# A change to a kernel

A Trainium2 kernel in raw Bass. Each change is traced through the code before it is run; then its result is given, and at the end why.

## The inputs

From the reference program:

~~~python
D_MODEL = 1024
BATCH = 1
SEQ = 256
DEPTH = 1
HEAD_DIM = 64
N_Q_HEADS = D_MODEL // HEAD_DIM
N_KV_HEADS = N_Q_HEADS // 4
Q_PER_KV = N_Q_HEADS // N_KV_HEADS
ATTN_WIDTH = N_Q_HEADS * HEAD_DIM
KV_WIDTH = N_KV_HEADS * HEAD_DIM
WINDOW = 128
ATTN_BLOCK = 128
ROPE_THETA = 10000.0
CONV_WIDTH = D_MODEL
CONV_KERNEL = 3
N_BRANCH = 2
IN_WIDTH = ATTN_WIDTH + 2 * KV_WIDTH + 3 * CONV_WIDTH + N_BRANCH * D_MODEL
N_EXPERTS = 32
TOP_K = 4
D_FF = D_MODEL
SWIGLU_LIMIT = 7.0
SWIGLU_ALPHA = 1.702
MOE_BLOCK = 128
RMS_EPS = 1e-5
kernel_name = "hybrid_swa_shortconv_moe_block"
_drawn_inputs = setup_inputs
def setup_inputs(seed: int = 0) -> dict:
    key = jax.random.key(seed)
    ks = jax.random.split(key, 20)
    f32 = jnp.float32
    nrm = lambda k, shape, s: jax.random.normal(k, shape, f32) * s
    L = DEPTH
    return {
        "x": nrm(ks[0], (BATCH, SEQ, D_MODEL), 1.0),
        "g_mix": 1.0 + nrm(ks[1], (L, D_MODEL), 0.02),
        "w_in": nrm(ks[2], (L, D_MODEL, IN_WIDTH), D_MODEL ** -0.5),
        "b_in": nrm(ks[3], (L, IN_WIDTH), 0.02),
        "sinks": nrm(ks[4], (L, N_Q_HEADS), 0.5),
        "w_conv": nrm(ks[5], (L, CONV_KERNEL, CONV_WIDTH), CONV_KERNEL ** -0.5),
        "w_attn_o": nrm(ks[6], (L, ATTN_WIDTH, D_MODEL), ATTN_WIDTH ** -0.5),
        "w_conv_o": nrm(ks[7], (L, CONV_WIDTH, D_MODEL), CONV_WIDTH ** -0.5),
        "w_out": nrm(ks[8], (L, D_MODEL, D_MODEL), D_MODEL ** -0.5),
        "g_ffn": 1.0 + nrm(ks[9], (L, D_MODEL), 0.02),
        "w_router": nrm(ks[10], (L, D_MODEL, N_EXPERTS), D_MODEL ** -0.5),
        "b_router": nrm(ks[11], (L, N_EXPERTS), 0.01),
        "w_gate": nrm(ks[12], (L, N_EXPERTS, D_MODEL, D_FF), D_MODEL ** -0.5),
        "b_gate": nrm(ks[13], (L, N_EXPERTS, D_FF), 0.02),
        "w_up": nrm(ks[14], (L, N_EXPERTS, D_MODEL, D_FF), D_MODEL ** -0.5),
        "b_up": nrm(ks[15], (L, N_EXPERTS, D_FF), 0.02),
        "w_down": nrm(ks[16], (L, N_EXPERTS, D_FF, D_MODEL), D_FF ** -0.5),
        "b_down": nrm(ks[17], (L, N_EXPERTS, D_MODEL), 0.02),
        "g_final": 1.0 + nrm(ks[18], (D_MODEL,), 0.02),
    }
def setup_inputs(seed=0):
    import zlib
    import numpy as np
    out = dict(_drawn_inputs(seed))
    spreads = {}
    factors = {'sinks': 4.911, 'b_gate': 6.776, 'b_up': 8.0, 'b_down': 6.53, 'g_final': 2.902}
    for name, (base, spread) in spreads.items():
        noise = np.random.default_rng([zlib.crc32(name.encode()), seed]).standard_normal(out[name].shape)
        drawn = base * np.exp(spread * noise) if base else spread * noise
        out[name] = __import__('jax').numpy.asarray(drawn.astype(out[name].dtype))
    for name, factor in factors.items():
        out[name] = (out[name] * factor).astype(out[name].dtype)
    return out
~~~

## The kernel

This version passes the check below. Parts that the changes do not touch are left out, as marked.

~~~python
from contextlib import ExitStack
import concourse.bass as bass
import numpy as np
from concourse import mybir
F32 = mybir.dt.float32
F32R = mybir.dt.float32r
BF16 = mybir.dt.bfloat16
I32 = mybir.dt.int32
U32 = mybir.dt.uint32
ALU = mybir.AluOpType
ACT = mybir.ActivationFunctionType
AX = mybir.AxisListType
P = 128
D = 1024
KB = D // P
T = 256
TT = T // P
HD = 64
NQ = D // HD
NKV = NQ // 4
NE = 32
TOPK = 4
EPS = 1e-5
LIMIT, ALPHA = 7.0, 1.702
CW = 64
CAP = 64
NJ = T * TOPK // CAP - 1
NK = T // CAP - 1
NEVER = 999.0
MASKED = -3.0e38
PW = 256
BQ = D // 4
NIN = 6 * NKV + 2
NP1 = NIN + 12
RING1 = 3
RUN = 4
RUNS = KB // RUN
RING = 40 // RUN
AREAS = RUN // 2
PHYS = [5, 2, 9, 3, 4, 1, 0, 6, 7, 8]
EARLY = 5
EP = 3 * RUNS
UNROLL = 5
MID = NE // UNROLL // 2
HALVED = (EP, RING, RING + 1, NE * EP - 4, NE * EP - 3, NE * EP - 2, NE * EP - 1)
SSQ0 = 2 + 2 * NKV
RSTD0 = 3
WARM, KEEP_WARM = 4, 2
PAIRS = ((4, 5), (0, 1), (2, 3))
Q_BANKS, C_BANKS = (2, 3), (0, 6)
assert EP * UNROLL % RING == 0 and NE % UNROLL == 2
C_ID, C_COL, C_FIRST = 0, 128, 136
C_TRI, C_ONE = 136, 264
C_IOTA, C_UP = 392, 456
C_SPENT = 520
C_SEL, C_M0, C_M1 = 520, 552, 680
C_COS, C_SIN = 936, 1192
C_W = C_SPENT + D
# ... lines 59 to 68 left out
    half = HD // 2
# ... lines 70 to 79 left out
    def __init__(self, eng, sem):
        self.eng, self.sem, self.n, self.base = eng, sem, 0, 0
    def link(self, ins):
        ins.then_inc(self.sem, 1)
        self.n += 1
        self.eng.wait_ge(self.sem, self.base + self.n)
    def begin_loop(self, i, per_turn):
        self.at, self.per_turn, self.before = self.n, per_turn, self.base
        self.base = self.before + i * per_turn
    def end_loop(self, turns):
        assert self.n - self.at == self.per_turn, (self.n - self.at, self.per_turn)
        self.base = self.before
        self.n = self.at + self.per_turn * turns
def hybrid_block(nc, A, out):
    ctx = ExitStack()
    with ctx:
        def sb(name, shape, dt=F32):
            return ctx.enter_context(nc.sbuf_tensor(name, shape, dt))
        def sem(name):
            return ctx.enter_context(nc.semaphore(name))
# ... lines 100 to 102 left out
        xres = sb("xres", [P, TT, D])
# ... lines 104 to 108 left out
        g2k = sb("g2k", [P, KB])
        work_at = -(-nc.sbuf_base // 32) * 32
        work = sb("work", [P, 5120])
# ... lines 112 to 124 left out
        psum = ctx.enter_context(nc.psum_tensor("psum", [P, 8, 512], F32))
        def slot(s):
            return ring[:, s // AREAS, (s % AREAS) * KB * PW:(s % AREAS + 1) * KB * PW]
        def parts(name, at, shape):
            return nc.alloc_sbuf_tensor_at(name, shape, F32R, offset=at)
        def at_slot(s):
            return ring_at + s * KB * PW * 4
# ... lines 132 to 148 left out
        V = ph1[:, 512:1024].rearrange("p (a c) -> p a c", a=TT)
# ... lines 150 to 161 left out
        S = work[:, 256:512]
        xe = work[:, 512:1024].rearrange("p (k c) -> p k c", k=KB)
        gm = work[:, 1024:1536]
        sg = work[:, 1536:2048]
        uc = work[:, 2048:2560]
        act = work[:, 2560:3072]
        act_runs = act.rearrange("p (h i r) -> p h i r", i=P, r=RUN)
        aT = work[:, 3072:3584].rearrange("p (k c) -> p k c", k=KB)
        aT_last = work[:, 4096:4608].rearrange("p (k c) -> p k c", k=KB)
        bdn = cst[0:NE, C_SPENT:C_SPENT + D]
        bias = work[:, 0:2 * BQ].rearrange("p (m c) -> p m c", m=2)
        bcut = nc.alloc_sbuf_tensor_at("bcut", [P, 3, 2, BQ], BF16, offset=work_at + 4 * 512)
        ysb = work[:, 3584:4096]
        ysq = work[:, 1024:3072].rearrange("p (b n) -> p b n", b=2 * TT)
        guarded = sb("guarded", [P, TT, TOPK + NE])
        lg = guarded[:, :, TOPK:TOPK + NE]
# ... lines 178 to 184 left out
        Gr = work[:, 4712:4840].rearrange("p (t c) -> p t c", t=TT)
# ... lines 186 to 193 left out
        ident, tri, ones = cst[:, C_ID:C_ID + P], cst[:, C_TRI:C_TRI + P], cst[:, C_ONE:C_ONE + P]
# ... lines 195 to 204 left out
        picked, pick_ready = sem("picked"), sem("pick_ready")
# ... lines 206 to 222 left out
        scores_ready, max_ready, p_ready, exp_ready = (sem("scores_ready"), sem("max_ready"), sem("p_ready"),
                                                       sem("exp_ready"))
        pT_turned, pT_ready, o_ready = sem("pT_turned"), sem("pT_ready"), sem("o_ready")
        branch_read, merged_ready, x1_ready = sem("branch_read"), sem("merged_ready"), sem("x1_ready")
        x1_turned, xT_ready, logits_ready = sem("x1_turned"), sem("xT_ready"), sem("logits_ready")
        x1_first, x1_first_turned, xT_first = sem("x1_first"), sem("x1_first_turned"), sem("xT_first")
        Gr_ready, half_gathered = sem("Gr_ready"), sem("half_gathered")
        shifted_ready, topexp_ready, M_ready, ranks_ready = (sem("shifted_ready"), sem("topexp_ready"),
                                                             sem("M_ready"), sem("ranks_ready"))
        nov_ready, wgt_ready, wT_turned, wT_ready = (sem("nov_ready"), sem("wgt_ready"), sem("wT_turned"),
                                                     sem("wT_ready"))
        Gw_ready, gathered, xe_ready, xe_half = sem("Gw_ready"), sem("gathered"), sem("xe_ready"), sem("xe_half")
        gmin_ready, sig_ready, act_ready = sem("gmin_ready"), sem("sig_ready"), sem("act_ready")
# ... lines 236 to 241 left out
        def pieces(w):
            return w.rearrange("(k p) n -> p k n", p=P)
# ... lines 244 to 246 left out
        KCOL, VCOL = D // PW, D // PW + 1
        first = (D + 512) // PW
        CB, CC, CX, GA, GC = (first + 4 * n for n in range(5))
        body_cols = [0, CC, CX, CB, GA, GC]
        def phys(r):
            return PHYS[r]
        def out_bank(i, t):
            n = NIN + 2 * NKV + i
            return n % 3 if t == 0 else {0: 5, NKV - 1: (n + 1) % 3}.get(i, n % 3)
        block = ctx.enter_context(nc.Block())
        @block.sync
        def _(sp):
            def load1(s, src):
                sp.dma_start(slot(s).rearrange("p (k n) -> p k n", k=KB), src).then_inc(piece_full[s], 16)
            for t in range(TT):
                sp.dma_start(xres[:, t, :], A["x"][0, t * P:(t + 1) * P, :]).then_inc(x_in[t], 16)
            load1(0, w_in[:, :, KCOL * PW:(KCOL + 1) * PW])
            load1(1, w_in[:, :, VCOL * PW:(VCOL + 1) * PW])
# ... lines 265 to 269 left out
            sp.dma_start(brt[:, :], A["b_router"][0:1, :].partition_broadcast(P)).then_inc(small_in, 16)
            sp.dma_start(g2k[:, :], A["g_ffn"][0].rearrange("(p k) -> p k", k=KB)).then_inc(small_in, 16)
            def load_run(e, p, r):
                s = phys(p % RING)
                src = experts[r // RUNS][bass.ds(e, 1), :, r % RUNS, :, :]
                sp.dma_start(ring[:, s, :], src.rearrange("a p r n -> p (a r n)")).then_inc(slot_full[s], 16)
            def load_halves(e, p, r, wait):
                s = phys(p % RING)
                src = experts[r // RUNS][e:e + 1, :, r % RUNS, :, :]
                for h, at in enumerate((slice(0, RUN // 2), slice(RUN // 2, RUN))):
                    wait(h)
                    sp.dma_start(ring[:, s, h * RUN * D // 2:(h + 1) * RUN * D // 2],
                                 src[:, :, at, :].rearrange("a p r n -> p (a r n)"),
                                 ).then_inc((half_full[HALVED.index(p)], slot_full[s])[h], 16)
            def slot_split(n):
                sp.wait_ge(wL0_ready, n + (1 - RING1))
                sp.wait_ge(wL1_ready, n + (1 - RING1))
# ... lines 287 to 291 left out
            def place_bias(part):
                if part < 2:
                    sp.wait_ge(bias_cut, part + 1)
                else:
                    sp.wait_ge(bias_rest, 2)
                for quarter in range(4):
                    sp.dma_start(bias3[(2 - part) * NE:(3 - part) * NE, :, quarter * BQ:(quarter + 1) * BQ],
                                 bcut[quarter:P:4, part, :, :]).then_inc(bias_out, 16)
# ... lines 300 to 332 left out
            def load_expert(e, c, wait):
                for r in range(EP):
                    if isinstance(e, int) and e * EP + r in HALVED:
                        load_halves(e, e * EP + r, r, lambda h: wait(r, h))
                    elif wait(r, phys((c * EP + r) % RING)):
                        load_run(e, c * EP + r, r)
# ... lines 339 to 389 left out
        def _(pe):
            def bank(b, lo=0, n=512):
                return psum[:, b, lo:lo + n]
# ... lines 393 to 422 left out
                def block(t, ks, within=None):
                    for k, x, w in [(k, x, wH) for k in ks for x in (low, high)] + [(k, high, wL) for k in ks]:
                        if w is wL and k == ks[0]:
                            if t == 0:
                                pe.wait_ge(wL0_ready, n + 1)
                                pe.wait_ge(wL1_ready, n + 1)
                            if within is not None:
                                within()
                        mm = pe.matmul(bank(b[t], t * PW, PW).rearrange("p (m n) -> p m n", m=2),
                                       x[:, k, t * P:(t + 1) * P], w[:, par, :, k, :],
                                       start=(k == 0 and x is low), stop=(k == KB - 1 and w is wL))
                    return mm
# ... lines 435 to 448 left out
            def turn_normed(done):
                for t in range(TT):
                    pe.wait_ge(normed_ready, t + 1)
                    for k in range(KB):
                        tr = pe.transpose(bank(3 + k // 2, (k % 2) * T + t * P, P), normed[:, t, k * P:(k + 1) * P], ident)
                        if t == TT - 1 and k % 2:
                            tr.then_inc(done, 1)
# ... lines 456 to 482 left out
            with pe.Fori(0, NKV) as i:
# ... lines 484 to 519 left out
                for kb in range(2):
                    for h in range(2):
                        mm = pe.matmul(o[64 * h:64 * h + 64, :, 1, :], vcur[:, kb, :],
                                       pT[:, 4 + 4 * h + kb:4 + 4 * h + kb + 3:2, :], start=(kb == 0), stop=(kb == 1),
                                       tile_position=(0, 64 * h))
                mm.then_inc(o_ready, 1)
                pe.wait_ge(z_ready, i + 1)
                pe.wait_ge(gates_ready, i * 2 + 2)
# ... lines 528 to 541 left out
            def turn_rows(i, t):
                for k in range(2):
                    at = i * PW + k * P
                    tr = pe.transpose(bank(3 + i % 3, k * T + t * P, P), xres[:, t, at:at + P], ident)
                return tr
            def turn_x1(i):
                pe.wait_ge(x1_ready, i + 1)
                for t in range(TT):
                    tr = turn_rows(i, t)
                tr.then_inc(x1_turned, 1)
            def route_rows(i, t):
                for k in range(2 * i, 2 * i + 2):
                    mm = pe.matmul(bank(7 - t, 0, NE), xT[:, k, t * P:(t + 1) * P], wr[:, k, :],
                                   start=(k == 0), stop=(k == KB - 1))
                return mm
            def route(i):
                pe.wait_ge(xT_ready, i + 1)
                for t in range(TT):
                    route_rows(i, t)
            def last_rows_first():
                pe.wait_ge(x1_first, 1)
                pe.wait_ge(xT_ready, 1)
                turn_rows(NKV - 1, 0).then_inc(x1_first_turned, 1)
                pe.wait_ge(xT_ready, NKV - 1)
                route_rows(NKV - 2, 0)
            pe.wait_ge(merged_ready, NKV - 1)
            for i in range(NKV):
                if i == 3:
                    pe.wait_ge(x1_ready, 1)
                project((out_bank(i, 0), out_bank(i, 1)), n, n % 2, (mH, mL), None if i == 0 else lambda: turn_x1(i - 1),
                        (lambda: pe.wait_ge(merged_ready, NKV)) if i == 0 else None,
                        last_rows_first if i == NKV - 1 else None)
                n += 1
# ... lines 575 to 583 left out
            def residual(t, h):
                pe.matmul(bank(2 * t + h), ident, xres[:, t, h * 512:(h + 1) * 512], start=True, stop=False,
                          skip_group_check=True)
# ... lines 587 to 589 left out
            one16, tr16 = tri16[:, P:2 * P], tri16[:, 0:P]
            pe.matmul(bank(7, 64, NE), tr16, Mb[:, 0, :], start=True, stop=True)
            pe.matmul(bank(7, 96, NE), one16, Mb[:, 0, :], start=True, stop=False)
            pe.matmul(bank(7, 96, NE), tr16, Mb[:, 1, :], start=False, stop=True)
            pe.matmul(bank(7, 128, NE), one16, Mb[:, 0, :], start=True, stop=False)
            pe.matmul(bank(7, 128, NE), one16, Mb[:, 1, :], start=False, stop=True).then_inc(ranks_ready, 1)
            def gather(nth, halves=range(RUNS), banks=(6, 6)):
                pe.wait_ge(Gr_ready, nth + 1)
                for h in halves:
                    for k in range(RUN * h, RUN * h + RUN):
                        for t in range(TT):
                            mm = pe.matmul(bank(banks[h], k * CW, CW), xres[:, t, :].rearrange("p (i k) -> p i k", k=KB)[:, :, k],
                                           Gr[:, t, :], start=(t == 0), stop=(t == TT - 1))
                    if banks[0] != banks[1] and h == 0:
                        mm.then_inc(half_gathered, 1)
                if RUNS - 1 in halves:
                    mm.then_inc(gathered, 1)
            def wide(b, src, first_p, uses, bias_of, base=None, between=None):
                if bias_of is not None:
                    for h in range(2):
                        pe.matmul(psum[64 * h:64 * h + 64, b, :], chosen[:, :], bias3[:, bias_of, h * 512:(h + 1) * 512],
                                  start=True, stop=False, tile_position=(0, 64 * h))
                for run in range(RUNS):
                    p = first_p + run
                    s = phys(p % RING)
                    if run and between is not None:
                        between()
                    halved = base is not None and base + p in HALVED
                    if base == 0 and p == 1:
                        pe.wait_ge(xe_ready, 1)
                    if halved:
                        pe.wait_ge(half_full[HALVED.index(base + p)], 16)
                    else:
                        pe.wait_ge(slot_full[s], uses(p))
                    w = ring[:, s, :].rearrange("p (k n) -> p k n", k=RUN)
                    for k2 in range(RUN):
                        if halved and k2 == RUN // 2:
                            pe.wait_ge(slot_full[s], uses(p))
                        k = RUN * run + k2
                        for h in range(2):
                            mm = pe.matmul(psum[64 * h:64 * h + 64, b, :], src[:, k, :], w[:, k2, h * 512:(h + 1) * 512],
                                           start=(bias_of is None and k == 0), stop=(k == KB - 1),
                                           tile_position=(0, 64 * h))
                        if base == 0 and p in (0, 1) and k2 == RUN // 2 - 1:
                            mm.then_inc(half_used, 1)
                    mm.then_inc(weights_used, 1)
            def scatter(nth, chunk):
                pe.wait_ge(ysb_ready, chunk)
                pe.wait_ge(S_ready, chunk)
                for t in range(TT):
                    for h in range(2):
                        pe.matmul(bank(2 * t + h), S[64 * h:64 * h + 64, t * P:(t + 1) * P],
                                  ysb[64 * h:64 * h + 64, :], start=False, stop=False, skip_group_check=True,
                                  tile_position=(64 * h, 0)).then_inc(scattered, 1)
            def turn_weights(j):
                pe.wait_ge(Gw_ready, j + 1)
                for t in range(TT):
                    tr = pe.transpose(bank(4, t * P, P), Gw[:, t, :, :].rearrange("p h c -> p (h c)"), ident)
                tr.then_inc(S_turned, 1)
            def turn_act(j):
                pe.wait_ge(act_ready, j + 1)
                for b in range(4):
                    tr = pe.transpose(bank(5, b * P, P), act_runs[:, b // RUN, :, b % RUN], ident)
                tr.then_inc(act_turned, 1)
            def turn_wgt():
                pe.wait_ge(wgt_ready, 1)
                for t in range(TT):
                    tr = pe.transpose(bank(6, t * P, P)[0:NE], wgt[:, t, 0:NE], ident)
                tr.then_inc(wT_turned, 1)
            def spread_down_bias():
                pe.wait_ge(bdn_in, 16)
                for t in range(TT):
                    for h in range(2):
                        pe.matmul(bank(2 * t + h), wT[:, t * P:(t + 1) * P], bdn[:, h * 512:(h + 1) * 512], start=False,
                                  stop=False, skip_group_check=True).then_inc(scattered, 1)
            def at(j, n):
                return isinstance(j, int) and j == n
            def expert(j, c, uses):
                base = (j - c) * EP if isinstance(j, int) else None
                if at(j, 0):
                    pe.wait_ge(xe_half, 1)
                else:
                    pe.wait_ge(xe_ready, j + 1)
                pe.wait_ge(picked, j + 1)
                if not at(j, 0):
# ... lines 675 to 678 left out
                if at(j, 1):
                    residual(0, 1)
                    residual(1, 1)
                wide(5, xe, c * EP + RUNS, uses, 1, base)
                if at(j, 0):
                    pe.wait_ge(wT_ready, 1)
                    gather(j + 1, range(1))
                else:
                    scatter(j, j)
                if at(j, MID * UNROLL + 1):
                    spread_down_bias()
                turn_act(j)
                turn_weights(j)
                if not at(j, 0):
                    gather(j + 1, range(1))
                pe.wait_ge(aT_ready, j + 1)
                if not at(j, 0):
                    pe.wait_ge(ysb_ready, j)
                wide(7, aT, c * EP + 2 * RUNS, uses, None, base, lambda: gather(j + 1, range(1, RUNS)))
            gather(0, banks=(6, 5))
            pe.wait_ge(bias_out, 16 * 12)
            def uses_in(it):
                return lambda p: it * (16 * UNROLL * EP // RING) + 16 * (p // RING + 1)
            def group(it):
                for c in range(UNROLL):
                    expert(it * UNROLL + c, c, uses_in(it))
            def last_pair():
                a, b, base, uses = NE - 2, NE - 1, (NE - 2) * EP, uses_in(NE // UNROLL)
                pe.wait_ge(xe_ready, a + 1)
                pe.wait_ge(picked, a + 1)
                pe.wait_ge(S_ready, a)
                wide(4, xe, 0, uses, 0, base)
                wide(5, xe, RUNS, uses, 1, base)
                gather(b)
                scatter(a, a)
                turn_act(a)
                turn_weights(a)
                pe.wait_ge(xe_ready, b + 1)
                pe.wait_ge(picked, b + 1)
                pe.wait_ge(S_ready, b)
# ... lines 719 to 721 left out
                def turn_last():
                    turn_act(b)
                    turn_weights(b)
# ... lines 725 to 738 left out
            with pe.If(nov > 0):
                pe.wait_ge(xe_ready, NE)
                for t in range(TT):
                    pe.transpose(psum[0:NE, 6, t * P:(t + 1) * P], pos[:, t, 0:NE], ident)
                for t in range(TT):
                    mm = pe.matmul(psum[0:NE, 6, 256:257], Mf[:, t, :], cst[:, C_ONE:C_ONE + 1], start=(t == 0),
                                   stop=(t == TT - 1))
                mm.then_inc(ov_pe, 1)
                pe.wait_ge(ov_dve, 1)
                pe.matmul(psum[0:NE, 6, 300:301], tri[0:NE, 0:NE], ovn, start=True, stop=True).then_inc(ov_pe, 1)
# ... lines 749 to 752 left out
                for t in range(TT):
                    pe.matmul(bank(6, 352 + (2 + t) * NJ, NJ), posT[:, t * P:(t + 1) * P], ovE, start=True, stop=False)
                    mm = pe.matmul(bank(6, 352 + (2 + t) * NJ, NJ), ones[0:NE, :], ovK, start=False, stop=True)
                mm.then_inc(ov_pe, 1)
                with pe.Fori(0, nov) as j:
                    def uses(p):
                        return j * 16 + 16 * ((NE * EP - 1 - p) // RING + 2)
                    gather(j + NE)
                    pe.wait_ge(xe_ready, j + (NE + 1))
                    pe.wait_ge(picked, j + (NE + 1))
                    wide(4, xe, 0, uses, 0)
                    wide(5, xe, RUNS, uses, 1)
                    turn_act(j + NE)
                    turn_weights(j + NE)
                    pe.wait_ge(aT_ready, j + (NE + 1))
# ... lines 768 to 770 left out
        def _(act_e):
# ... lines 772 to 776 left out
            def square_sums(col):
                for t in range(TT):
                    nc.scalar.activation(normed[:, t, :], xres[:, t, :], ACT.Square,
                                         accum_out=small[:, col + t:col + t + 1]).then_inc(ssq_ready, 1)
            def split_high(n, s, uses, par, fresh=False, rise=1):
                act_e.wait_ge(piece_full[s], uses)
                for m in range(2):
                    if not fresh:
                        act_e.wait_ge(blocks_done, n * 2 + (m - 3))
                    nc.scalar.copy(wH[:, par, m, :, :],
                                   slot(s).rearrange("p (k n) -> p k n", k=KB)[:, :, m * P:(m + 1) * P],
                                   ).then_inc(wH_ready, rise if m == 0 else 1)
            def split_high_in_turn(i, c):
                split_high(i * 6 + (2 + c), (2 + c) % RING1, i * 32 + 16 * ((2 + c) // RING1 + 1), c % 2)
# ... lines 791 to 812 left out
            for odd in range(2):
                for h in range(2):
                    nc.scalar.copy(kd[64 * h:64 * h + 64, odd:NKV:2, :], kT[64 * odd:64 * odd + 64, :, :]).then_inc(kz_ready, 1)
            with act_e.Fori(0, NKV) as i:
                act_e.wait_ge(rotated, i + 1)
# ... lines 818 to 838 left out
                act_e.wait_ge(z_ready, i + 1)
                nc.scalar.copy(zH[:, bass.ds(i * 2, 2), :], ycv).then_inc(zH_ready, 1)
                for which, b, col, due in ((ga, 0, GA, 7), (gc, 1, GC, 8)):
                    act_e.wait_ge(blocks_done, i * 12 + 2 * due)
# ... lines 843 to 847 left out
                    if which is ga:
                        split_high_in_turn(i, 6)
                        act_e.wait_ge(pT_turned, i + 1)
                        nc.scalar.copy(pT[:, 0:4, :].rearrange("p n q -> p (n q)"), psum[:, 3, :]).then_inc(pT_ready, 1)
                        nc.scalar.copy(pT[:, 4:12, :].rearrange("p n q -> p (n q)"),
                                       psum[:, 4:6, :].rearrange("p b n -> p (b n)")).then_inc(pT_ready, 1)
# ... lines 854 to 858 left out
            def sum_high(i):
                act_e.wait_ge(msum_ready, i + 1)
                nc.scalar.copy(mH[:, 2 * i:2 * i + 2, :], raw).then_inc(mH_ready, 1)
            for n in range(NIN, NIN + 2 * NKV):
                if n in (NIN + 2, NIN + 4):
# ... lines 864 to 866 left out
                    else:
                        act_e.wait_ge(bias_rest, 1)
                    nc.scalar.copy(bcut[:, part, :, :], bias).then_inc(bias_cut, 1)
                if n > NIN:
                    split_high(n + 1, (n + 1) % RING1, 16 * ((n + 1) // RING1 + 1), (n + 1) % 2)
# ... lines 872 to 877 left out
                        act_e.wait_ge(merged_ready, i)
                if n < NIN + 2 * NKV - 1:
                    for m in range(2):
                        act_e.wait_ge(blocks_done, 2 * n + m + 1)
                        nc.scalar.copy((raw, swp)[second][:, m, :], psum[:, PAIRS[n % 3][m], T:2 * T]).then_inc(low_taken, 1)
            sum_high(NKV - 1)
            def split_piece(n):
                split_high(n, n % RING1, 16 * (n // RING1 + 1), n % 2)
            def turn_piece(i):
                act_e.wait_ge(x1_turned, i + 1)
                nc.scalar.copy(xT[:, 2 * i:2 * i + 2, :].rearrange("p k t -> p (k t)"),
                               psum[:, 3 + i % 3, :]).then_inc(xT_ready, 1)
            n = NIN + 2 * NKV
# ... lines 891 to 905 left out
            nc.scalar.activation(below, below, ACT.Exp).then_inc(topexp_ready, 1)
            def take_act(j, to=aT):
                act_e.wait_ge(act_turned, j + 1)
                nc.scalar.copy(to.rearrange("p (h b) c -> p b h c", h=2),
                               psum[:, 5, :].rearrange("p (b h c) -> p b h c", b=4, h=2)).then_inc(aT_ready, 1)
            def take_y(used):
                act_e.wait_ge(weights_used, used)
                nc.scalar.copy(ysb, psum[:, 7, :]).then_inc(ysb_ready, 1)
            def squash(j):
                act_e.wait_ge(gmin_ready, j + 1)
                nc.scalar.activation(sg, gm, ACT.Sigmoid, scale=ALPHA).then_inc(sig_ready, 1)
            act_e.wait_ge(wT_turned, 1)
            nc.scalar.copy(wT[:, :], psum[0:NE, 6, 0:256]).then_inc(wT_ready, 1)
            for j in range(UNROLL):
                squash(j)
                take_act(j)
                take_y((j + 1) * EP)
            with act_e.Fori(1, NE // UNROLL) as it:
                for c in range(UNROLL):
                    j = it * UNROLL + c
                    squash(j)
                    take_act(j)
                    take_y(it * (UNROLL * EP) + (c + 1) * EP)
            a, b = NE - 2, NE - 1
            squash(a)
            take_act(a)
            squash(b)
            take_act(b, aT_last)
            take_y(NE * EP - RUNS)
            take_y(NE * EP)
            act_e.wait_ge(ysb_ready, NE)
            act_e.wait_ge(nov_ready, 1)
            nov = act_e.value_load(novt[0:1, 0:1], min_val=0, max_val=NJ)
            with act_e.If(nov > 0):
                with act_e.Fori(0, nov) as j:
                    squash(j + NE)
                    take_act(j + NE)
                    take_y(j * EP + (NE + 1) * EP)
            for b in range(2 * TT):
                act_e.wait_ge(scattered, nov * 4 + (4 * NE + b + 1))
                nc.scalar.activation(ysq[:, b, :], psum[:, b, :], ACT.Square, scale=D ** -0.5,
                                     accum_out=small[:, 44 + b:45 + b]).then_inc(ssq_ready, 1)
            for t, h in ((0, 0), (0, 1), (1, 0)):
                act_e.wait_ge(rstd_ready, RSTD0 + t + 1)
                act_e.wait_ge(x2g_ready, 2 * t + h + 1)
                done = normed[:, t, h * 512:(h + 1) * 512]
                nc.scalar.activation(done, done, ACT.Copy, scale=small[:, 52 + t:53 + t]).then_inc(out_ready[t][h], 1)
        @block.vector
        def _(dve):
            v = nc.vector
            steps = Steps(dve, dve_step)
            def ms(col):
                v.tensor_scalar(small[:, col + 2:col + 4], small[:, col:col + 2], 1.0 / D, EPS, ALU.mult,
                                ALU.add).then_inc(ms_ready, 1)
            def rotate(dst):
                for quarter in range(4):
                    a, b = 32 * quarter, 32 * (quarter ^ 1)
                    ins = v.tensor_copy(swp[a:a + 32, :, :], raw[b:b + 32, :, :])
                steps.link(ins)
                cos = cst[:, C_COS:C_COS + T].unsqueeze(1).broadcast_to([P, 2, T])
                sin = cst[:, C_SIN:C_SIN + T].unsqueeze(1).broadcast_to([P, 2, T])
                v.tensor_tensor(dst, raw, cos, ALU.mult)
                steps.link(v.tensor_tensor(swp, swp, sin, ALU.mult))
                v.tensor_tensor(dst, dst, swp, ALU.add).then_inc(rotated, 1)
            def split_low(n, par):
                if isinstance(n, int) and n == 0:
                    dve.wait_ge(first_high, 2)
                else:
                    dve.wait_ge(wH_ready, n * 2 + 2)
                s = (n if isinstance(n, int) else par[0]) % RING1
                p2 = n % 2 if isinstance(n, int) else par[1]
                v.tensor_tensor(wL[:, p2, 1, :, :], slot(s).rearrange("p (k n) -> p k n", k=KB)[:, :, P:2 * P],
                                wH[:, p2, 1, :, :].bitcast(F32), ALU.subtract).then_inc(wL1_ready, 1)
            def split_low_in_turn(i, c):
                split_low(i * 6 + (2 + c), (2 + c, c % 2))
# ... lines 981 to 988 left out
            for t in range(TT):
                dve.wait_ge(rstd_ready, t + 1)
                v.tensor_scalar(normed[:, t, :], xres[:, t, :], small[:, 4 + t:5 + t], None, ALU.mult).then_inc(normed_ready, 1)
            dve.wait_ge(par_turned, 1)
            v.tensor_copy(parT[:, :], psum[:, 7, 0:92]).then_inc(par_ready, 1)
# ... lines 994 to 1156 left out
            v.tensor_tensor(Mb[:, :, :], less4[:, :, TOPK:TOPK + NE], lg, ALU.not_equal).then_inc(M_ready, 1)
            v.tensor_tensor(below, lg, top8[:, :, 0:1].broadcast_to([P, TT, NE]), ALU.subtract).then_inc(shifted_ready, 1)
            dve.wait_ge(M_ready, 1)
            steps.link(v.tensor_tensor(Mr0, Mb[:, :, 0:1].rearrange("p t e -> p (t e)"), small[:, 10:12], ALU.mult))
            dve.wait_ge(ranks_ready, 1)
            for t in range(TT):
                ins = v.tensor_scalar(Gr[:, t, :], count_up, psum[:, 7, 64 + t * NE:65 + t * NE], Mr0[:, t:t + 1], ALU.is_equal,
                                      ALU.mult)
            ins.then_inc(Gr_ready, 1)
            steps.link(v.scalar_tensor_tensor(pos[:, :, 0:NE], psum[:, 7, 64:128].rearrange("p (t e) -> p t e", t=TT),
                                              -NEVER, Mb[:, :, :], ALU.add, ALU.mult))
            def one_hot(nth, table, at):
                dve.wait_ge(gathered, nth)
                for t in range(TT):
                    ins = v.tensor_scalar(Gr[:, t, :], iota, table[:, t, at], small[:, 10 + t:11 + t], ALU.is_equal, ALU.mult)
                ins.then_inc(Gr_ready, 1)
            steps.link(v.tensor_copy(Mf[:, :, :], Mb[:, :, :]))
            dve.wait_ge(topexp_ready, 1)
# ... lines 1175 to 1179 left out
            def one_hot_weights(j, table, weights, at):
                for t in range(TT):
                    ins = v.tensor_scalar(Gw[:, t, :, :], iota.unsqueeze(1).broadcast_to([P, 2, CW]), table[:, t, at],
                                          weights[:, t, at], ALU.is_equal, ALU.mult)
                ins.then_inc(Gw_ready, 1)
            def swiglu(j, used):
                dve.wait_ge(weights_used, used + RUNS)
                v.tensor_scalar(gm, psum[:, 4, :], LIMIT, None, ALU.min).then_inc(gmin_ready, 1)
                dve.wait_ge(gmin_ready, j + 1)
                dve.wait_ge(sig_ready, j + 1)
                steps.link(v.tensor_tensor(gm, gm, sg, ALU.mult))
                dve.wait_ge(weights_used, used + 2 * RUNS)
                steps.link(v.tensor_scalar(uc, psum[:, 5, :], LIMIT, -LIMIT, ALU.min, ALU.max))
                v.scalar_tensor_tensor(act, uc, 1.0, gm, ALU.add, ALU.mult).then_inc(act_ready, 1)
            def take_weights(j):
                dve.wait_ge(S_turned, j + 1)
                v.tensor_copy(S, psum[:, 4, 0:256]).then_inc(S_ready, 1)
            def take_xe(nth):
                dve.wait_ge(gathered, nth + 1)
                v.tensor_tensor(xe, psum[:, 6, :].rearrange("p (k c) -> p k c", k=KB), g2k[:, :].unsqueeze(2).broadcast_to([P, KB, CW]),
                                ALU.mult).then_inc(xe_ready, 1)
            for h in range(RUNS):
                ks = slice(RUN * h, RUN * h + RUN)
                dve.wait_ge((half_gathered, gathered)[h], 1)
                v.tensor_tensor(xe[:, ks, :], psum[:, 6 - h, :].rearrange("p (k c) -> p k c", k=KB)[:, ks, :],
                                g2k[:, ks].unsqueeze(2).broadcast_to([P, RUN, CW]), ALU.mult).then_inc((xe_half, xe_ready)[h], 1)
            steps.link(v.tensor_copy(cnt[:, :], psum[:, 7, 128:128 + NE]))
            for k in range(NK):
                ins = v.tensor_scalar(more[:, k * NE:(k + 1) * NE], cnt[:, :], float((k + 1) * CAP), None, ALU.is_gt)
            steps.link(ins)
            steps.link(v.tensor_reduce(small[:, 54:55], more[:, :], AX.X, ALU.add))
            v.tensor_copy(novt[:, :], small[:, 54:55]).then_inc(nov_ready, 1)
# ... lines 1212 to 1264 left out
            def times_gain(b):
                dve.wait_ge(ssq_ready, SSQ0 + b + 1)
                t, at = b // 2, slice((b % 2) * 512, (b % 2 + 1) * 512)
                v.tensor_tensor(normed[:, t, at], psum[:, b, :], gbc[:, at], ALU.mult).then_inc(x2g_ready, 1)
            def mean_square(t):
                dve.wait_ge(ssq_ready, SSQ0 + 2 * t + 2)
                v.tensor_scalar(small[:, 48 + t:49 + t], small[:, 44 + 2 * t:45 + 2 * t], small[:, 45 + 2 * t:46 + 2 * t], EPS,
                                ALU.add, ALU.add).then_inc(ms_ready, 1)
# ... lines 1273 to 1283 left out
            def rstd(nth, col):
                pool.wait_ge(ms_ready, nth)
                g.tensor_tensor(small[:, col + 4:col + 6], small[:, col + 2:col + 4],
                                cst[:, C_COL + 1:C_COL + 2].broadcast_to([P, 2]), ALU.pow).then_inc(rstd_ready, 1)
# ... lines 1288 to 1293 left out
            def split_low(n, s, par):
                if isinstance(n, int) and n == 0:
                    pool.wait_ge(first_high, 1)
                else:
                    pool.wait_ge(wH_ready, n * 2 + 1)
                g.tensor_tensor(wL[:, par, 0, :, :], slot(s).rearrange("p (k n) -> p k n", k=KB)[:, :, 0:P],
                                wH[:, par, 0, :, :].bitcast(F32), ALU.subtract).then_inc(wL0_ready, 1)
# ... lines 1301 to 1320 left out
            def choose(e, nth):
                if nth is not None:
                    pool.wait_ge(act_turned, nth)
                g.tensor_copy(chosen[:, :], pick[:, bass.ds(e, 1)].broadcast_to([3 * NE, CW])).then_inc(picked, 1)
# ... lines 1325 to 1339 left out
_INS = ["x", "g_mix", "w_in", "b_in", "sinks", "w_conv", "w_attn_o", "w_conv_o", "w_out", "g_ffn", "w_router", "b_router",
        "w_gate", "b_gate", "w_up", "b_up", "w_down", "b_down", "g_final"]
def kernel(**inputs):
# ... lines 1343 to 1348 left out
    for name, a in given.items():
        arrays[f"in_{name}"] = a
        args[name] = nc.dram_tensor(f"in_{name}", a.shape, mybir.dt.from_np(a.dtype), kind="ExternalInput").ap()
    out = nc.dram_tensor("out_0", (1, T, D), F32, kind="ExternalOutput").ap()
# ... lines 1353 to 1356 left out
~~~

## The check

Each version is built for the chip and then run in the instruction-level simulator with its race detector on. The run must end, and the outputs must be finite and agree with the reference within bounds. A version can fail by a data race, a semaphore race, a deadlock, NaN or inf, wrong values, a read of memory that it has not written, or a refusal by the build. The simulator fills memory that was never written with NaN and refuses most reads of bytes that still belong to an earlier tile. The race detector takes semaphore waits and drains, with what follows from them, as order. Queue order serves between TensorE's matmuls and transposes, except in the row-tile case below; on another engine it does not order a compute instruction's write after an earlier compute instruction's read, whatever the distance. It also counts as data races, when nothing orders them, two engines on one PSUM bank and 32-partition quadrant, reads included; two matmuls from different row tiles of one tiling mode into one bank and quadrant; and two Pool instructions in which different Q7 cores both read or both write the same 16 partitions, the cores being counted from each operand's start partition. A wait on an engine's compute instruction covers its earlier compute instructions. Most reads of SBUF or PSUM bytes last written under another tensor's name are refused, padding included.

## Change 1, to the kernel above

~~~diff
--- before.py
+++ after.py
@@ -168,6 +168,7 @@
         act_runs = act.rearrange("p (h i r) -> p h i r", i=P, r=RUN)
         aT = work[:, 3072:3584].rearrange("p (k c) -> p k c", k=KB)
         aT_last = work[:, 4096:4608].rearrange("p (k c) -> p k c", k=KB)
+        rows = work[:, 4096:4608]
         bdn = cst[0:NE, C_SPENT:C_SPENT + D]
         bias = work[:, 0:2 * BQ].rearrange("p (m c) -> p m c", m=2)
         bcut = nc.alloc_sbuf_tensor_at("bcut", [P, 3, 2, BQ], BF16, offset=work_at + 4 * 512)
@@ -226,7 +227,8 @@
         branch_read, merged_ready, x1_ready = sem("branch_read"), sem("merged_ready"), sem("x1_ready")
         x1_turned, xT_ready, logits_ready = sem("x1_turned"), sem("xT_ready"), sem("logits_ready")
         x1_first, x1_first_turned, xT_first = sem("x1_first"), sem("x1_first_turned"), sem("xT_first")
-        Gr_ready, half_gathered = sem("Gr_ready"), sem("half_gathered")
+        Gr_ready, rows_ready, xe_turned = sem("Gr_ready"), sem("rows_ready"), sem("xe_turned")
+        rows_half, first_turned = sem("rows_half"), sem("first_turned")
         shifted_ready, topexp_ready, M_ready, ranks_ready = (sem("shifted_ready"), sem("topexp_ready"),
                                                              sem("M_ready"), sem("ranks_ready"))
         nov_ready, wgt_ready, wT_turned, wT_ready = (sem("nov_ready"), sem("wgt_ready"), sem("wT_turned"),
@@ -593,17 +595,25 @@
             pe.matmul(bank(7, 96, NE), tr16, Mb[:, 1, :], start=False, stop=True)
             pe.matmul(bank(7, 128, NE), one16, Mb[:, 0, :], start=True, stop=False)
             pe.matmul(bank(7, 128, NE), one16, Mb[:, 1, :], start=False, stop=True).then_inc(ranks_ready, 1)
-            def gather(nth, halves=range(RUNS), banks=(6, 6)):
+            def gather(nth):
                 pe.wait_ge(Gr_ready, nth + 1)
-                for h in halves:
-                    for k in range(RUN * h, RUN * h + RUN):
-                        for t in range(TT):
-                            mm = pe.matmul(bank(banks[h], k * CW, CW), xres[:, t, :].rearrange("p (i k) -> p i k", k=KB)[:, :, k],
-                                           Gr[:, t, :], start=(t == 0), stop=(t == TT - 1))
-                    if banks[0] != banks[1] and h == 0:
-                        mm.then_inc(half_gathered, 1)
-                if RUNS - 1 in halves:
-                    mm.then_inc(gathered, 1)
+                for t in range(TT):
+                    x_runs = xres[:, t, :].rearrange("p (i h r) -> p i h r", h=RUNS, r=RUN)
+                    for h in range(RUNS):
+                        mm = pe.matmul(psum[64 * h:64 * h + 64, 6, :].rearrange("p (i r) -> p i r", r=RUN), Gr[:, t, :],
+                                       x_runs[:, :, h, :], start=(t == 0), stop=(t == TT - 1), tile_position=(0, 64 * h))
+                mm.then_inc(gathered, 1)
+            def turn_xe(nth):
+                pe.wait_ge(rows_ready, nth + 1)
+                for r in range(RUN):
+                    tr = pe.transpose(bank(6, r * P, P), rows.rearrange("p (i r) -> p i r", r=RUN)[:, :, r], ident)
+                tr.then_inc(xe_turned, 1)
+            def turn_first():
+                for half, came in enumerate((rows_half, rows_ready)):
+                    pe.wait_ge(came, 1)
+                    for r in range(2 * half, 2 * half + 2):
+                        tr = pe.transpose(bank(5 - half, r * P, P), rows.rearrange("p (i r) -> p i r", r=RUN)[:, :, r], ident)
+                    tr.then_inc((first_turned, xe_turned)[half], 1)
             def wide(b, src, first_p, uses, bias_of, base=None, between=None):
                 if bias_of is not None:
                     for h in range(2):
@@ -615,8 +625,6 @@
                     if run and between is not None:
                         between()
                     halved = base is not None and base + p in HALVED
-                    if base == 0 and p == 1:
-                        pe.wait_ge(xe_ready, 1)
                     if halved:
                         pe.wait_ge(half_full[HALVED.index(base + p)], 16)
                     else:
@@ -625,6 +633,8 @@
                     for k2 in range(RUN):
                         if halved and k2 == RUN // 2:
                             pe.wait_ge(slot_full[s], uses(p))
+                        if base == 0 and p == 0 and k2 == RUN // 2:
+                            pe.wait_ge(xe_ready, 1)
                         k = RUN * run + k2
                         for h in range(2):
                             mm = pe.matmul(psum[64 * h:64 * h + 64, b, :], src[:, k, :], w[:, k2, h * 512:(h + 1) * 512],
@@ -682,7 +692,7 @@
                 wide(5, xe, c * EP + RUNS, uses, 1, base)
                 if at(j, 0):
                     pe.wait_ge(wT_ready, 1)
-                    gather(j + 1, range(1))
+                    gather(j + 1)
                 else:
                     scatter(j, j)
                 if at(j, MID * UNROLL + 1):
@@ -690,12 +700,13 @@
                 turn_act(j)
                 turn_weights(j)
                 if not at(j, 0):
-                    gather(j + 1, range(1))
+                    gather(j + 1)
                 pe.wait_ge(aT_ready, j + 1)
                 if not at(j, 0):
                     pe.wait_ge(ysb_ready, j)
-                wide(7, aT, c * EP + 2 * RUNS, uses, None, base, lambda: gather(j + 1, range(1, RUNS)))
-            gather(0, banks=(6, 5))
+                wide(7, aT, c * EP + 2 * RUNS, uses, None, base, lambda: turn_xe(j + 1))
+            gather(0)
+            turn_first()
             pe.wait_ge(bias_out, 16 * 12)
             def uses_in(it):
                 return lambda p: it * (16 * UNROLL * EP // RING) + 16 * (p // RING + 1)
@@ -708,8 +719,9 @@
                 pe.wait_ge(picked, a + 1)
                 pe.wait_ge(S_ready, a)
                 wide(4, xe, 0, uses, 0, base)
+                gather(b)
                 wide(5, xe, RUNS, uses, 1, base)
-                gather(b)
+                turn_xe(b)
                 scatter(a, a)
                 turn_act(a)
                 turn_weights(a)
@@ -758,6 +770,7 @@
                     def uses(p):
                         return j * 16 + 16 * ((NE * EP - 1 - p) // RING + 2)
                     gather(j + NE)
+                    turn_xe(j + NE)
                     pe.wait_ge(xe_ready, j + (NE + 1))
                     pe.wait_ge(picked, j + (NE + 1))
                     wide(4, xe, 0, uses, 0)
@@ -881,6 +894,9 @@
                         act_e.wait_ge(blocks_done, 2 * n + m + 1)
                         nc.scalar.copy((raw, swp)[second][:, m, :], psum[:, PAIRS[n % 3][m], T:2 * T]).then_inc(low_taken, 1)
             sum_high(NKV - 1)
+            def take_rows(nth):
+                act_e.wait_ge(gathered, nth + 1)
+                nc.scalar.copy(rows, psum[:, 6, :]).then_inc(rows_ready, 1)
             def split_piece(n):
                 split_high(n, n % RING1, 16 * (n // RING1 + 1), n % 2)
             def turn_piece(i):
@@ -914,20 +930,30 @@
             def squash(j):
                 act_e.wait_ge(gmin_ready, j + 1)
                 nc.scalar.activation(sg, gm, ACT.Sigmoid, scale=ALPHA).then_inc(sig_ready, 1)
+            act_e.wait_ge(gathered, 1)
+            for half, done in enumerate((rows_half, rows_ready)):
+                runs = [x.rearrange("p (i r) -> p i r", r=RUN)[:, :, 2 * half:2 * half + 2] for x in (rows, psum[:, 6, :])]
+                nc.scalar.copy(*runs).then_inc(done, 1)
             act_e.wait_ge(wT_turned, 1)
             nc.scalar.copy(wT[:, :], psum[0:NE, 6, 0:256]).then_inc(wT_ready, 1)
             for j in range(UNROLL):
                 squash(j)
+                if j == 0:
+                    take_rows(j + 1)
                 take_act(j)
+                if j:
+                    take_rows(j + 1)
                 take_y((j + 1) * EP)
             with act_e.Fori(1, NE // UNROLL) as it:
                 for c in range(UNROLL):
                     j = it * UNROLL + c
                     squash(j)
                     take_act(j)
+                    take_rows(j + 1)
                     take_y(it * (UNROLL * EP) + (c + 1) * EP)
             a, b = NE - 2, NE - 1
             squash(a)
+            take_rows(b)
             take_act(a)
             squash(b)
             take_act(b, aT_last)
@@ -938,6 +964,7 @@
             nov = act_e.value_load(novt[0:1, 0:1], min_val=0, max_val=NJ)
             with act_e.If(nov > 0):
                 with act_e.Fori(0, nov) as j:
+                    take_rows(j + NE)
                     squash(j + NE)
                     take_act(j + NE)
                     take_y(j * EP + (NE + 1) * EP)
@@ -1194,15 +1221,23 @@
             def take_weights(j):
                 dve.wait_ge(S_turned, j + 1)
                 v.tensor_copy(S, psum[:, 4, 0:256]).then_inc(S_ready, 1)
+            def gained(hs):
+                return (xe.rearrange("p (h r) c -> p h r c", h=RUNS)[:, hs],
+                        psum[:, 6, :].rearrange("p (r h c) -> p h r c", r=RUN, h=RUNS)[:, hs],
+                        g2k.rearrange("p (h r) -> p h r", h=RUNS)[:, hs])
             def take_xe(nth):
-                dve.wait_ge(gathered, nth + 1)
-                v.tensor_tensor(xe, psum[:, 6, :].rearrange("p (k c) -> p k c", k=KB), g2k[:, :].unsqueeze(2).broadcast_to([P, KB, CW]),
-                                ALU.mult).then_inc(xe_ready, 1)
-            for h in range(RUNS):
-                ks = slice(RUN * h, RUN * h + RUN)
-                dve.wait_ge((half_gathered, gathered)[h], 1)
-                v.tensor_tensor(xe[:, ks, :], psum[:, 6 - h, :].rearrange("p (k c) -> p k c", k=KB)[:, ks, :],
-                                g2k[:, ks].unsqueeze(2).broadcast_to([P, RUN, CW]), ALU.mult).then_inc((xe_half, xe_ready)[h], 1)
+                dve.wait_ge(xe_turned, nth + 1)
+                for h in range(RUNS):
+                    to, turned, gain = gained(h)
+                    ins = v.tensor_tensor(to, turned, gain.unsqueeze(2).broadcast_to([P, RUN, CW]), ALU.mult)
+                ins.then_inc(xe_ready, 1)
+            for half in range(2):
+                dve.wait_ge((first_turned, xe_turned)[half], 1)
+                rs = slice(2 * half, 2 * half + 2)
+                v.tensor_tensor(xe.rearrange("p (h r) c -> p h r c", h=RUNS)[:, :, rs],
+                                psum[:, 5 - half, :].rearrange("p (r h c) -> p h r c", r=RUN, h=RUNS)[:, :, rs],
+                                g2k.rearrange("p (h r) -> p h r", h=RUNS)[:, :, rs].unsqueeze(3).broadcast_to([P, RUNS, 2, CW]),
+                                ALU.mult).then_inc((xe_half, xe_ready)[half], 1)
             steps.link(v.tensor_copy(cnt[:, :], psum[:, 7, 128:128 + NE]))
             for k in range(NK):
                 ins = v.tensor_scalar(more[:, k * NE:(k + 1) * NE], cnt[:, :], float((k + 1) * CAP), None, ALU.is_gt)
~~~

### Trace

1. The diff, in order.
   - `rows` names `work[:, 4096:4608]`, the columns of `aT_last`.
   - `half_gathered` goes; `rows_ready, xe_turned, rows_half, first_turned` come.
   - `gather` now writes slot-major rows into bank 6 in two column tiles. `turn_xe` transposes `rows` into bank 6. `turn_first` uses banks 5 and 4.
   - In `wide`, the first expert's `xe_ready` wait moves from p == 1 to p == 0, k2 == 2.
   - `expert`, the start, `last_pair` and the overflow loop call the new functions.
   - Act gains `take_rows` and a two-part first copy.
   - DVE gains `gained`, a new `take_xe`, and a first take from banks 5 and 4.

2. Gather shapes. Stationary `Gr[:, t, :]` is [128, 64]. Moving `x_runs[:, :, h, :]` is [128, 128, 4], with i stepping 8 and r stepping 1. The output `psum[64h:64h+64, 6, :]` seen as (i r) is 64 x 512 fp32, one bank. The result is out[c, i, r] = sum over t of Gr[t, c] * x[t, 8i + 4h + r]. Each h opens with `start=(t == 0)`. Does the h = 1 start clear the bits of h = 0? The Trainium skill (PSUM) limits the zero region to the quadrants written: 0-63 for h = 0 and 64-127 for h = 1. They do not meet. Both tiles sit in row tile 0, so there is no row-tile conflict.

3. Index check after the transpose. Input `rows[:, :, r]` is [(h c), i], so the output is bank[i, r, h, c] at column 128r + 64h + c. DVE reads `"p (r h c) -> p h r c"` and writes xe[k = 4h + r]. The gain is g2k[p, 4h + r] = g_ffn[8p + k]. Element 8i + 4h + r matches it. Values are right. Each first-take operand has at most three free dimensions, and one tensor input is in PSUM, which VectorE may read. The transpose is fp32 in and fp32 out.

4. Semaphore counts. `gathered` reaches 1 from gather(0), nth + 1 afterwards, and 32 after gather(31). `rows_ready` is 1 from the first copy's second half, then `take_rows(j + 1)` for j = 0..29 gives 31, and `take_rows(b)` gives 32. `xe_turned` is 1 from `turn_first`, then one per `turn_xe`, 32 in all. The overflow trip j = 0 waits for `gathered` 33, `rows_ready` 33 and `xe_turned` 33; each is produced in that trip.

5. Can the new order deadlock?
   - At j = 0, PE does gather(1), then `turn_act(0)`. Act does `squash(0)`, `take_rows(1)`, `take_act(0)`. Each wait is met.
   - At j = 7, PE does `turn_act`, `turn_weights`, gather(8), and waits for `aT_ready` 8. Act does `take_act(7)`, then `take_rows(8)`. PE's `turn_xe(8)` between the runs waits for `rows_ready` 9, which Act gives before `take_y(7)`.
   - In the last pair, gather(31) precedes wide(5), and Act takes the rows after `squash(a)`, which needs only wide(4). It closes.

6. Reuse of bank 6 in steady state. gather(8) follows PE's wait `xe_ready` j + 1 = 8, so DVE's read for nth 7 is over. `turn_xe(8)` follows `rows_ready` 9, so Act's read is over. At j = 0, `wT_ready` precedes gather(1). No overlap.

7. Reuse of `rows` and `xe`. Act rewrites `rows` for nth + 1 only after `gathered` nth + 2, which PE issues after `turn_xe(nth)`. `take_act(b, aT_last)` waits for `act_turned` 32, after `turn_xe(31)` on PE. In overflow, gather(32) comes after the reads of `aT_last`. DVE rewrites xe after `xe_turned`, whose transposes follow wide(5). Which other names lie in columns 4096-4607 during routing is decided by left-out lines, so that stays open.

8. The first copy is split. Act writes r = 0, 1 of each group of four, then r = 2, 3, while PE reads r = 0, 1 after `rows_half`. The bytes are interleaved but disjoint. PE writes bank 5, then bank 4, while Act reads bank 6. Different banks.

9. The first turn's banks. `bank(5 - half, r * P)`: half 0 gives bank 5, columns 0-255; half 1 gives bank 4, columns 256-511. DVE reads `psum[:, 5 - half, :]` at the same columns. Its bank 5 read raises `xe_half`, its bank 4 read raises `xe_ready`. Bank 4's earlier Act reader `turn_piece(1)` is covered by the `xT_ready` waits in routing.

10. Who next writes bank 4? Expert 0 on PE: `if at(j, 0): pe.wait_ge(xe_half, 1)`, then `pe.wait_ge(picked, j + 1)`. The gate pass follows; its call is left out, but `swiglu` reads gates from `psum[:, 4, :]` after the first RUNS pieces, and the last pair spells the same pass as `wide(4, xe, ..., 0, base)`. `wide` opens with two bias matmuls, `start=True`, over all 512 columns of bank 4 on partitions 0-63 and 64-127. Then come k = 0 and 1. Only at k2 == 2 does it reach `pe.wait_ge(xe_ready, 1)`.

11. Does anything earlier order the bank 4 read before those matmuls? `xe_half` 1 means only that DVE finished reading bank 5. DVE then waits for `xe_turned` 1 and reads bank 4. PE has already issued that transpose and runs on. `bias_out` comes from SP's DMAs, whose printed waits are `bias_cut` and `bias_rest`. `picked` comes from Pool's copy of `pick`, with no printed wait on DVE's second take. `slot_full` and `half_full` count weight loads. None of them contains the bank 4 read.

12. Was the old form exposed in this way? It read bank 6 before `xe_half` and bank 5 before `xe_ready`, while the gate pass wrote bank 4. Bank 5 was next written by wide(5), after the `xe_ready` wait at p == 1. In the new form the half read last lies in the bank written first, and the wait sits behind the write.

13. Consequence. DVE's read of bank 4, columns 256-511, is unordered with PE's writes to the same bytes on all four quadrants. The Trainium skill (PSUM) names a TensorE write beside a VectorE read in one bank and quadrant a collision. If PE wins, the r = 2, 3 rows of xe would also be bias values. The detector judges order, so the race is reported before values count.

14. Ranking. The unordered bank 4 access at the first expert comes first. The unseen users of the `rows` columns are only a possibility. The remaining counts, shapes and orders hold. The forecast is a data race between the first expert's gate matmuls and DVE's second take; a hidden wait in the omitted lines of `expert` is the main thing that could alter it.

Verdict before the run: it fails with a data race (chance of passing: 6 in 100).

### Result

The version failed with a data race.

~~~text
PsumBankConflict: PSUM bank conflict (core 0): PE WRITE(psum) and the earlier DVE READ(psum) both use PSUM bank 4, partitions 0-31, and nothing orders them: the earlier instruction is DVE instruction #261 and engine PE is only synchronized with DVE instructions through #260.
Prior Instruction I-4817 : DVE TensorTensor wait:S[xe_turned]>=1 out=[dt.float32@work_set+640:[[5120, 128], [256, 2], [1, 128]]] in=[dt.float32@psum_set+2304:[[4096, 128], [64, 2], [128, 2], [1, 64]], dt.float32@g2k_set+2:[[8, 128], [4, 2], [1, 2], [0, 64]]] op=AluOpType.mult  update:S[xe_ready]++1
Current Instruction I-1687 :  PE Matmult wait:S[picked]>=1 out=[dt.float32@psum_set+2048:[[4096, 64], [1, 512]]] in=[dt.bfloat16@bias3_set:[[2048, 96], [1, 512]], dt.bfloat16@chosen_set:[[64, 96], [1, 64]]] start_tensor_calc=True stop_tensor_calc=False tile_size=(128, 64) tile_position=(0, 0) 
~~~

## Trying a fix

Steps 10 and 11 found it: I-1687 is the gate pass's bias matmul and I-4817 (DVE #261) the bank 4 take; PE knows only #260, the bank 5 take behind `xe_half`. Swapping the banks puts bank 4 behind `xe_half` and bank 5 behind `xe_ready`.

~~~diff
--- before.py
+++ after.py
@@ -613,5 +613,5 @@
                     pe.wait_ge(came, 1)
                     for r in range(2 * half, 2 * half + 2):
-                        tr = pe.transpose(bank(5 - half, r * P, P), rows.rearrange("p (i r) -> p i r", r=RUN)[:, :, r], ident)
+                        tr = pe.transpose(bank(4 + half, r * P, P), rows.rearrange("p (i r) -> p i r", r=RUN)[:, :, r], ident)
                     tr.then_inc((first_turned, xe_turned)[half], 1)
             def wide(b, src, first_p, uses, bias_of, base=None, between=None):
@@ -1236,5 +1236,5 @@
                 rs = slice(2 * half, 2 * half + 2)
                 v.tensor_tensor(xe.rearrange("p (h r) c -> p h r c", h=RUNS)[:, :, rs],
-                                psum[:, 5 - half, :].rearrange("p (r h c) -> p h r c", r=RUN, h=RUNS)[:, :, rs],
+                                psum[:, 4 + half, :].rearrange("p (r h c) -> p h r c", r=RUN, h=RUNS)[:, :, rs],
                                 g2k.rearrange("p (h r) -> p h r", h=RUNS)[:, :, rs].unsqueeze(3).broadcast_to([P, RUNS, 2, CW]),
                                 ALU.mult).then_inc((xe_half, xe_ready)[half], 1)
~~~

Bank 4 is now read before `xe_half` rises, which PE awaits ahead of the gate matmuls; bank 5 is read before `xe_ready`, awaited inside that pass and so before `wide(5, ...)`. Columns and counts stay. Older readers of both banks are covered by the routing waits and `rows_half`. The remaining risk is a later fault the race hid, chiefly whether DVE supplies `Gr_ready` for the `gather(b)` now placed before the last pair's up pass; the order of its left-out lines decides that. Chance of passing: 85 in 100.

The patched version passed the check.

The run confirms that the swapped banks close the reported conflict, with no second fault behind it in the simulator; the patched version was not run on a chip. The patch cures the fault: it adds no wait, and the split take and the gate pass's late `xe_ready` wait remain. That older readers of both banks are covered, and that DVE supplies `Gr_ready` for `gather(b)`, rested on left-out lines. Waiting for `xe_ready` before the gate matmuls would also do, with more order.

## Why change 1 failed

The deciding rule, in the message and in the Trainium skill on PSUM, is that two engines on one bank and quadrant need an order. Before the change, both first reads lay outside the bank that the gate pass writes.

A chip would be harmed if the two overlap: the skill states that such a pair raises `PSUM_COLLISION` and that colliding reads return wrong data. Not run.

The trace in hindsight. The forecast was right. Steps 9 to 11 decided it, and they hold. The counts in step 4 recompute to 32, 32 and 32. Steps 10 and 11 rested on the gate call left out of `expert` and on the unseen callers of `choose`; the message confirms the unordered pair. Step 7 rested on left-out lines for the reads of `aT_last` and for the earlier users of the `rows` columns. The patched version keeps `rows` there and passed, so those doubts close for the check only.

To carry over. When a consumer's wait is split or moved later inside a matmul pass, check that the pass, bias matmuls included, writes no PSUM bank and quadrant ahead of that wait whose read only the later semaphore covers, unless something else orders the two.
